# A change to a kernel

A Trainium2 kernel in Tile for eight cores. Each change is traced through the code before it is run; then its result is given, and at the end why.

## The inputs

From the reference program:

~~~python
D_MODEL = 1024
BATCH = 1
SEQ = 2048
DEPTH = 1
EXPAND = 2
D_INNER = EXPAND * D_MODEL
D_SB = D_INNER // 2
D_SSD = D_INNER - D_SB
SB_HEAD_DIM = 64
SB_HEADS = D_SB // SB_HEAD_DIM
SB_BLOCK = 128
SSD_HEAD_DIM = 64
SSD_HEADS = D_SSD // SSD_HEAD_DIM
SSD_GROUPS = 2
SSD_STATE = 128
SSD_CHUNK = 128
CONV_W = 4
CONV_DIM = D_SSD + 2 * SSD_GROUPS * SSD_STATE
D_IN_PROJ = 4 * D_SB + D_SSD + CONV_DIM + SSD_HEADS
EPS = 1e-6
kernel_name = "hymba_stickbreaking_ssd_layer"
_drawn_inputs = setup_float32
def setup_float32(seed: int = 0) -> dict:
    key = jax.random.key(0)
    ks = jax.random.split(key, 14)
    f32 = jnp.float32
    x = jax.random.normal(ks[0], (BATCH, SEQ, D_MODEL), f32)
    norm_w = 1.0 + 0.02 * jax.random.normal(ks[1], (DEPTH, D_MODEL), f32)
    w_in = jax.random.normal(ks[2], (DEPTH, D_MODEL, D_IN_PROJ), f32) * D_MODEL ** -0.5
    q_norm_w = 1.0 + 0.02 * jax.random.normal(ks[3], (DEPTH, SB_HEAD_DIM), f32)
    k_norm_w = 1.0 + 0.02 * jax.random.normal(ks[4], (DEPTH, SB_HEAD_DIM), f32)
    conv_w = jax.random.normal(ks[5], (DEPTH, CONV_W, CONV_DIM), f32) * CONV_W ** -0.5
    conv_b = 0.01 * jax.random.normal(ks[6], (DEPTH, CONV_DIM), f32)
    u = jax.random.uniform(ks[7], (DEPTH, SSD_HEADS), f32)
    dt0 = jnp.exp(u * (math.log(0.1) - math.log(0.001)) + math.log(0.001))
    dt_bias = dt0 + jnp.log(-jnp.expm1(-dt0))
    A_log = jnp.log(jax.random.uniform(ks[8], (DEPTH, SSD_HEADS), f32, minval=1.0, maxval=16.0))
    D_skip = 1.0 + 0.02 * jax.random.normal(ks[9], (DEPTH, SSD_HEADS), f32)
    sb_norm_w = 1.0 + 0.02 * jax.random.normal(ks[10], (DEPTH, D_SB), f32)
    ssd_norm_w = 1.0 + 0.02 * jax.random.normal(ks[11], (DEPTH, D_SSD), f32)
    w_out = jax.random.normal(ks[12], (DEPTH, D_INNER, D_MODEL), f32) * D_INNER ** -0.5
    return {"x": x, "norm_w": norm_w, "w_in": w_in, "q_norm_w": q_norm_w,
            "k_norm_w": k_norm_w, "conv_w": conv_w, "conv_b": conv_b,
            "dt_bias": dt_bias, "A_log": A_log, "D_skip": D_skip,
            "sb_norm_w": sb_norm_w, "ssd_norm_w": ssd_norm_w, "w_out": w_out}
def setup_float32(seed=0):
    import zlib
    import numpy as np
    out = dict(_drawn_inputs(seed))
    spreads = {}
    factors = {'q_norm_w': 8.0,
     'k_norm_w': 8.0,
     'conv_b': 7.279,
     'D_skip': 7.032,
     'sb_norm_w': 5.843,
     'ssd_norm_w': 5.686}
    for name, (base, spread) in spreads.items():
        noise = np.random.default_rng([zlib.crc32(name.encode()), seed]).standard_normal(out[name].shape)
        drawn = base * np.exp(spread * noise) if base else spread * noise
        out[name] = __import__('jax').numpy.asarray(drawn.astype(out[name].dtype))
    for name, factor in factors.items():
        out[name] = (out[name] * factor).astype(out[name].dtype)
    return out
def setup_inputs():
    return {k: jnp.asarray(v).astype(jnp.bfloat16) for k, v in setup_float32(0).items()}
~~~

## The kernel

This version passes the check below.

~~~python
from concourse import bass, mybir
F32 = mybir.dt.float32
BF = mybir.dt.bfloat16
AF = mybir.ActivationFunctionType
ALU = mybir.AluOpType
AX = mybir.AxisListType
EPS = 1e-6
NEG = -29952.0
def input_shard_spec():
    return {}
def hi16(ap):
    names = " ".join("abcd"[i] for i in range(len(ap.shape) - 2))
    v = ap.bitcast(BF)
    return v.rearrange(f"p {names} (f two) -> p {names} f two", two=2)[..., 1]
def kernel(tc, ins, outs):
    nc = tc.nc
    x, w_in, w_out, out = ins["x"], ins["w_in"], ins["w_out"], outs[0]
    PS = bass.MemoryType.PSUM
    groups = [list(range(8))]
    pid = nc.sync.partition_id()
    pid_act = nc.scalar.partition_id()
    NoSync = mybir.DependencyInfo(mybir.DependencyClass.NoSync, mybir.DependencyReason.DATA)
    def after(inst, prev):
        tc.add_manual_dep(inst.ins, prev.ins.name, NoSync, reason="engine order")
    from itertools import cycle
    stream = cycle(range(4))
    from contextlib import ExitStack
    es = ExitStack()
    with es, nc.allow_non_contiguous_dma(reason="small parameter loads"):
        cst = es.enter_context(tc.tile_pool(name="cst", bufs=1))
        per = es.enter_context(tc.tile_pool(name="per", bufs=1))
        ps = es.enter_context(tc.tile_pool(name="ps", bufs=1, space=PS))
        spp = es.enter_context(tc.tile_pool(name="spp", bufs=1))
        lat = spp
        def k2(name, shape, dt=F32):
            return spp.tile(shape, dt, name=name, tag="k2", bufs=6)
        def mmt(name, dt=F32, tag="mm", bufs=3):
            return ps.tile([128, 512 if dt == F32 else 1024], dt, name=name, tag=tag, bufs=bufs)
        st = per.tile([128, 2, 2, 1024], BF, name="st", tag="st", bufs=1)
        xo = st[:, 0]
        LT = 5
        stage = per.tile([128, 12, 1024], BF, name="stage", tag="e3", bufs=1)
        def xload(a, b):
            nc.sync.dma_start(out=stage[:, a:b, :], in_=x[0, a * 128:b * 128, :].rearrange("(T p) d -> p T d", p=128))
        xload(0, 2)
        nc.sync.dma_start(out=xo[:, 0, :], in_=x[0, bass.ds(pid * 128, 128), :])
        nc.scalar.dma_start(out=xo[:, 1, :], in_=x[0, bass.ds(pid_act * 128 + 1024, 128), :])
        ident = cst.tile([128, 128], BF, name="ident")
        nc.gpsimd.memset(ident[:], 0.0)
        nc.gpsimd.affine_select(out=ident[:], in_=ident[:], compare_op=ALU.not_equal, fill=1.0, base=0, pattern=[[-1, 128]], channel_multiplier=1)
        mhalf = cst.tile([128, 8], F32, name="mhalf")
        nc.vector.memset(mhalf[:], -0.5)
        qkw = cst.tile([128, 2], BF, name="qkw")
        hp = cst.tile([128, 3, 2], BF, name="hp")
        nw = cst.tile([128, 8], BF, name="nw")
        nc.sync.dma_start(out=nw[:], in_=ins["norm_w"][0, :].rearrange("(k p) -> p k", p=128))
        W1 = per.tile([128, 8, 386], BF, name="W1", tag="W1", bufs=1)
        W2 = per.tile([128, 8, 256], BF, name="W2", tag="W2", bufs=1)
        W3 = per.tile([128, 8, 192], BF, name="W3", tag="W3", bufs=1)
        grp4 = pid // 4 * 4
        def wload(dst, off):
            n = dst.shape[2]
            return nc.sync.dma_start(out=dst, in_=w_in[0, :, bass.ds(off, n)].rearrange("(k p) c -> p k c", p=128))
        for s in range(3):
            wload(W1[:, :, s * 128:(s + 1) * 128], pid * 128 + s * 1024)
        wload(W1[:, :, 384:386], pid * 2 + 6656)
        xload(2, LT)
        for h in range(2):
            nc.sync.dma_start(out=qkw[h * 64:h * 64 + 64, 0:1], in_=ins["q_norm_w"][0, :].rearrange("(p o) -> p o", o=1))
            nc.sync.dma_start(out=qkw[h * 64:h * 64 + 64, 1:2], in_=ins["k_norm_w"][0, :].rearrange("(p o) -> p o", o=1))
        for i, nm in enumerate(("dt_bias", "A_log", "D_skip")):
            nc.sync.dma_start(out=hp[:, i, :], in_=ins[nm][0:1, bass.ds(pid * 2, 2)].to_broadcast([128, 2]))
        cw = cst.tile([128, 2, 5], BF, name="cw")
        onw = cst.tile([128, 16], BF, name="onw")
        def rsq(dst, src, scale, n):
            a = nc.gpsimd.tensor_scalar(out=dst, in0=src, scalar1=scale, scalar2=EPS, op0=ALU.mult, op1=ALU.add)
            return a, nc.gpsimd.tensor_tensor(out=dst, in0=dst, in1=mhalf[:, 0:n], op=ALU.pow)
        def late_loads(behind):
            ld = []
            ld.append(wload(W3[:, :, 0:128], pid * 128 + 5120))
            ld.append(wload(W3[:, :, 128:160], pid * 32 + 6144))
            ld.append(wload(W3[:, :, 160:192], pid * 32 + 6400))
            for i, rows, off in ((0, slice(0, 128), pid * 128), (1, slice(0, 32), pid * 32 + 1024), (1, slice(32, 64), pid * 32 + 1280)):
                n = rows.stop - rows.start
                ld.append(nc.sync.dma_start(out=cw[rows, i, 0:4], in_=ins["conv_w"][0, :, bass.ds(off, n)].rearrange("w p -> p w")))
                ld.append(nc.sync.dma_start(out=cw[rows, i, 4:5], in_=ins["conv_b"][0, bass.ds(off, n)].rearrange("(p o) -> p o", o=1)))
            for s in range(2):
                ld.append(wload(W2[:, :, s * 128:(s + 1) * 128], pid * 128 + (3 + s) * 1024))
            ld.append(nc.sync.dma_start(out=onw[:, 0:8], in_=ins["sb_norm_w"][0, :].rearrange("(k p) -> p k", p=128)))
            ld.append(nc.sync.dma_start(out=onw[:, 8:16], in_=ins["ssd_norm_w"][0, :].rearrange("(k p) -> p k", p=128)))
            for i in ld:
                tc.add_manual_dep(i.ins, behind.ins.name, mybir.DependencyInfo(mybir.DependencyClass.Sync, mybir.DependencyReason.DATA), reason="behind the all-gather")
        rl = [cst.tile([128, 1], F32, name=f"rl{T}") for T in range(LT)]
        def local(T):
            xt = stage[:, T, :]
            tpp = mmt("tpl", BF)
            for k in range(8):
                nc.tensor.transpose(tpp[:, k * 128:(k + 1) * 128], xt[:, k * 128:(k + 1) * 128], ident[:])
            nc.vector.tensor_tensor(out=stage[:, LT + T, :].rearrange("p (k t) -> p k t", k=8), in0=tpp[:].rearrange("p (k t) -> p k t", k=8),
                                    in1=nw[:].unsqueeze(2).to_broadcast([128, 8, 128]), op=ALU.mult)
            ss = cst.tile([128, 1], F32, name=f"ssl{T}")
            hn = k2("hn", [128, 1024], BF)
            nc.scalar.activation(hn[:], xt, AF.Square, accum_out=ss[:])
            return rsq(rl[T][:], ss[:], 1.0 / 1024, 1)
        hT = [per.tile([128, 8, 8, 128], BF, name=f"hT{p}", tag="big", bufs=2) for p in range(2)]
        hown = [st[:, 1, p, :].rearrange("p (k t) -> p k t", k=8) for p in range(2)]
        pw = local(0)[1]
        for p in range(2):
            ssx = cst.tile([128, 1], F32, name=f"ssx{p}")
            hn = k2("hn", [128, 1024], BF)
            nc.scalar.activation(hn[:], xo[:, p, :], AF.Square, accum_out=ssx[:])
            rx = cst.tile([128, 1], F32, name=f"rx{p}")
            a, b = rsq(rx[:], ssx[:], 1.0 / 1024, 1)
            after(a, pw)
            pw = b
            nc.vector.tensor_scalar(out=hn[:], in0=xo[:, p, :], scalar1=rx[:], scalar2=None, op0=ALU.mult)
            tpp = mmt("tpx", BF)
            for k in range(8):
                nc.tensor.transpose(tpp[:, k * 128:(k + 1) * 128], hn[:, k * 128:(k + 1) * 128], ident[:])
            hw = nc.vector.tensor_tensor(out=hown[p], in0=tpp[:].rearrange("p (k t) -> p k t", k=8),
                                         in1=nw[:].unsqueeze(2).to_broadcast([128, 8, 128]), op=ALU.mult)
            with tc.collective(replica_groups=groups, stream=next(stream), shared_outs=[hT[p][:]], sems=1) as cc:
                (rs,) = cc.sems
                inc = cc.remote_dma_broadcast_einops(hT[p][:].rearrange("p r k t -> p r (k t)"), st[:, 1, p, :], remote_sem=rs, repeat="R p f -> S p R f")
                cc.wait_inc(rs, inc, acquire=[hT[p][:]])
        def h_tile(T, k):
            if T < LT and T not in projected:
                return stage[:, LT + T, k * 128:k * 128 + 128]
            return hT[T // 8][:, T % 8, k, :]
        a, pw1 = local(1)
        after(a, pw)
        pw = pw1
        late_loads(hw)
        ones = cst.tile([128, 128], BF, name="ones")
        nc.vector.memset(ones[:], 1.0)
        nones = cst.tile([128, 128], BF, name="nones")
        nc.vector.memset(nones[:], -1.0)
        ntri = cst.tile([128, 128], BF, name="ntri")
        after(nc.gpsimd.affine_select(out=ntri[:], in_=nones[:], compare_op=ALU.is_gt, fill=0.0, base=0, pattern=[[-1, 128]], channel_multiplier=1), pw)
        zero = cst.tile([128, 128], BF, name="zero")
        nc.vector.memset(zero[:], 0.0)
        sbmask = cst.tile([128, 128], BF, name="sbmask")
        after(nc.gpsimd.affine_select(out=sbmask[:], in_=zero[:], compare_op=ALU.is_gt, fill=NEG, base=0, pattern=[[1, 128]], channel_multiplier=-1), pw)
        sdmask = cst.tile([128, 128], BF, name="sdmask")
        after(nc.gpsimd.affine_select(out=sdmask[:], in_=zero[:], compare_op=ALU.is_ge, fill=NEG, base=0, pattern=[[1, 128]], channel_multiplier=-1), pw)
        onesf = cst.tile([128, 128], F32, name="onesf")
        nc.vector.memset(onesf[:], 1.0)
        triuf = cst.tile([128, 128], F32, name="triuf")
        after(nc.gpsimd.affine_select(out=triuf[:], in_=onesf[:], compare_op=ALU.is_ge, fill=0.0, base=0, pattern=[[1, 128]], channel_multiplier=-1), pw)
        triu = cst.tile([128, 128], BF, name="triu")
        nc.vector.tensor_copy(triu[:], triuf[:])
        qz = [per.tile([128, 2048], BF, name=f"qz{h}") for h in range(2)]
        for h in range(2):
            nc.vector.memset(qz[h][64 - 64 * h:128 - 64 * h, :], 0.0)
        kT = per.tile([128, 2048], BF, name="kT")
        v = per.tile([128, 16, 128], BF, name="v")
        dtr = per.tile([128, 16, 2], F32, name="dtr")
        wqk = cst.tile([128, 1], F32, name="wqk")
        nc.vector.tensor_scalar(out=wqk[:], in0=qkw[:, 0:1], scalar1=qkw[:, 1:2], scalar2=0.125, op0=ALU.mult, op1=ALU.mult)
        projected = set()
        def proj_qkv(T):
            acc = mmt("pqkv")
            for k in range(8):
                nc.tensor.matmul(acc[:, 0:386], lhsT=h_tile(T, k), rhs=W1[:, k, :], start=(k == 0), stop=(k == 7))
            rs_ = k2("raw", [128, 2, 4, 64])
            raw, sq = rs_[:, 0], rs_[:, 1]
            rf = raw.rearrange("p a b -> p (a b)")
            projected.add(T)
            if T < LT:
                nc.scalar.activation(rf, acc[:, 0:256], AF.Copy, scale=rl[T][:])
                nc.scalar.activation(v[:, T, :], acc[:, 256:384], AF.Copy, scale=rl[T][:])
                nc.vector.scalar_tensor_tensor(out=dtr[:, T, :], in0=acc[:, 384:386], scalar=rl[T][:], in1=hp[:, 0, :], op0=ALU.mult, op1=ALU.add)
            else:
                nc.scalar.copy(rf, acc[:, 0:256])
                nc.scalar.copy(v[:, T, :], acc[:, 256:384])
                nc.vector.tensor_tensor(out=dtr[:, T, :], in0=acc[:, 384:386], in1=hp[:, 0, :], op=ALU.add)
            nc.scalar.activation(sq.rearrange("p a b -> p (a b)"), rf, AF.Square)
            ss = cst.tile([128, 4], F32, name="ssq", tag="ssq", bufs=4)
            red = nc.vector.tensor_reduce(ss[:], sq, axis=AX.X, op=ALU.add)
            rq = cst.tile([128, 4], F32, name="rq", tag="rq", bufs=4)
            rsq(rq[:], ss[:], 1.0 / 64, 4)
            def scaled(nxt=None):
                qn = spp.tile([128, 4, 64], BF, name="qn", tag="qn", bufs=4)
                i = nc.vector.tensor_tensor(out=qn[:], in0=raw, in1=rq[:].unsqueeze(2).to_broadcast([128, 4, 64]), op=ALU.mult)
                if nxt is not None:
                    after(i, nxt)
                return qn
            return scaled, red
        def turn_qk(T, qn):
            tq = mmt("tq", BF, tag="mm", bufs=3)
            qf = qn[:].rearrange("p a b -> p (a b)")
            nc.tensor.transpose(tq[:, 0:128], qf[:, 0:128], ident[:])
            nc.tensor.transpose(tq[:, 128:256], qf[:, 128:256], ident[:])
            sl = slice(T * 128, T * 128 + 128)
            for h in range(2):
                hs = slice(64 * h, 64 * h + 64)
                nc.vector.tensor_scalar(out=qz[h][hs, sl], in0=tq[hs, 0:128], scalar1=wqk[hs, :], scalar2=None, op0=ALU.mult)
            nc.scalar.copy(kT[:, sl], tq[:, 128:256])
        xbc_t = per.tile([128, 3, 2048], BF, name="xbc", tag="xbc", bufs=1)
        xbc = [xbc_t[:, i, :] for i in range(3)]
        cwf = cst.tile([128, 2, 5], F32, name="cwf")
        dgs = {}
        def late_constants(behind):
            for i, n in enumerate(NCH):
                after(nc.vector.tensor_copy(cwf[0:n, i, :], cw[0:n, i, :]), behind)
                dgs[i] = spp.tile([128, 4, 128], BF, name="dg", tag="dg", bufs=2)
                for t in range(4):
                    nc.vector.tensor_scalar(out=dgs[i][0:n, t, 0:n], in0=ident[0:n, 0:n], scalar1=cwf[0:n, i, t:t + 1], scalar2=None, op0=ALU.mult)
        U = {}
        NCH = (128, 64)
        conv_out = [xbc[0], None]
        def proj_xbc(i, q4):
            n = NCH[i]
            if q4 == 0:
                if i == 1:
                    if not e3a:
                        e3a.append(per.tile([128, 6, 2048], BF, name="e3a", tag="e3", bufs=1))
                    conv_out[1] = e3a[0][0:64, 0, :]
            acc = mmt("pc")
            for k in range(8):
                nc.tensor.matmul(acc[0:n, :], lhsT=W3[:, k, i * 128:i * 128 + n], rhs=hT[q4 // 2][:, 4 * (q4 % 2):4 * (q4 % 2) + 4, k, :], start=(k == 0), stop=(k == 7))
            u = spp.tile([128, 516], BF, name="U", tag="U", bufs=3)
            if q4 == 0:
                nc.vector.memset(u[0:n, 0:3], 0.0)
            else:
                nc.vector.tensor_copy(u[0:n, 0:3], U[i, q4 - 1][0:n, 512:515])
            (nc.scalar.copy if i else nc.vector.tensor_copy)(u[0:n, 3:515], acc[0:n, :])
            U[i, q4] = u
        ON_DVE = ((0, 0), (0, 1), (0, 2))
        def conv(i, q4):
            n = NCH[i]
            if (i, q4) in ON_DVE:
                u = U[i, q4]
                acc = k2("cva", [128, 512])[:]
                nc.vector.tensor_scalar(out=acc, in0=u[:, 0:512], scalar1=cwf[:, i, 0:1], scalar2=cwf[:, i, 4:5], op0=ALU.mult, op1=ALU.add)
                for t in (1, 2, 3):
                    o = acc if t < 3 else conv_out[i][:, 512 * q4:512 * q4 + 512]
                    nc.vector.scalar_tensor_tensor(out=o, in0=u[:, t:t + 512], scalar=cwf[:, i, t:t + 1], in1=acc, op0=ALU.mult, op1=ALU.add)
                return
            cv = mmt("cv")
            for t in range(4):
                nc.tensor.matmul(cv[0:n, :], lhsT=dgs[i][0:n, t, 0:n], rhs=U[i, q4][0:n, t:t + 512], start=(t == 0), stop=(t == 3))
            co = conv_out[i][:, 512 * q4:512 * q4 + 512]
            if i:
                nc.scalar.activation(co, cv[0:n, :], AF.Identity, bias=cwf[0:n, i, 4:5])
            else:
                nc.vector.tensor_scalar(out=co, in0=cv[0:n, :], scalar1=cwf[0:n, i, 4:5], scalar2=None, op0=ALU.add)
            if (i, q4) == (1, 3):
                share_bc()
        bcd = nc.dram_tensor("bc_all", [512, 2048], BF)
        def share_bc():
            with tc.collective(replica_groups=groups, stream=next(stream), shared_outs=[bcd[:, :]], sems=1) as cc:
                (rs,) = cc.sems
                inc = cc.remote_dma_broadcast_einops(bcd[:, :], conv_out[1], remote_sem=rs, repeat="R p f -> S (R p) f")
                cc.wait_inc(rs, inc, acquire=[bcd[:, :]])
            bv = bcd[:, :].rearrange("(r k p) f -> r k p f", k=2, p=32)
            for k in range(2):
                for r in range(4):
                    nc.sync.dma_start(out=xbc[1 + k][32 * r:32 * r + 32, :], in_=bv[bass.ds(grp4 + r, 1), k, :, :].rearrange("o p f -> (o p) f"))
        zh = per.tile([128, 16, 256], BF, name="zh", tag="st", bufs=1)
        zdone = set()
        def proj_z(T):
            acc = mmt("pz")
            for k in range(8):
                nc.tensor.matmul(acc[:, 0:256], lhsT=h_tile(T, k), rhs=W2[:, k, :], start=(k == 0), stop=(k == 7))
            nc.vector.tensor_copy(zh[:, T, :], acc[:, 0:256])
            zdone.add(T)
        Et = {}
        e3a = []
        def alloc_e(Q):
            if Q == 1:
                if not e3a:
                    e3a.append(per.tile([128, 6, 2048], BF, name="e3a", tag="e3", bufs=1))
                e3_1 = e3a[0][:, 2:4, :]
            if Q == 0:
                e0 = per.tile([128, 2, 1280], BF, name="e0", tag="L1", bufs=1)
            elif Q == 2:
                e2 = per.tile([128, 4, 2048], BF, name="e2", tag="Eo", bufs=1)
            elif Q == 3:
                e3 = per.tile([128, 6, 2048], BF, name="e3", tag="e3", bufs=1)
            for J in range(Q + 1):
                for h in range(2):
                    if Q == 0:
                        Et[Q, J, h] = e0[:, h, :]
                    elif J == Q:
                        Et[Q, J, h] = per.tile([128, 1280], BF, name=f"E{Q}{J}{h}", tag="Ed", bufs=4)[:]
                    elif Q == 1:
                        Et[Q, J, h] = e3_1[:, h, :]
                    elif Q == 3:
                        Et[Q, J, h] = e3[:, 2 * J + h, :]
                    else:
                        Et[Q, J, h] = e2[:, 2 * J + h, :]
        DOFF = [0, 512, 896, 1152]
        def evw(Q, J, h, b):
            if J == Q:
                return Et[Q, J, h][:, DOFF[b]:DOFF[b] + 512 - 128 * b], 128 * b
            return Et[Q, J, h][:, 512 * b:512 * b + 512], 0
        G = {}
        Yd = {}
        class Step:
            def __init__(self, u, Q, j1, h):
                self.u, self.Q, self.j1, self.h = u, Q, j1, h
                self.diag = j1 >= 4 * Q
                self.offs = [max(0, 128 * (j - 4 * Q)) for j in (j1, j1 - 1)]
            def first(self):
                S = spp.tile([128, 1024], F32, name="S", tag="S", bufs=4)
                self.z, self.S = [], []
                at = 0
                Q, h = self.Q, self.h
                for a in range(2):
                    j, off = self.j1 - a, self.offs[a]
                    n = 512 - off
                    z = mmt("z", tag=f"z{self.u % 2}", bufs=2)
                    nc.tensor.matmul(z[:, 0:n], lhsT=kT[:, j * 128:(j + 1) * 128], rhs=qz[h][:, Q * 512 + off:Q * 512 + 512], start=True, stop=True)
                    if self.diag:
                        nc.tensor.matmul(z[:, 0:128], lhsT=ident[:], rhs=sbmask[:], start=False, stop=True, skip_group_check=True)
                    nc.scalar.activation(S[:, at:at + n], z[:, 0:n], AF.Softplus)
                    self.z.append(z)
                    self.S.append(S[:, at:at + n])
                    at += n
                self.out = None
                self.Y = [None, self.S[0]]
                if self.diag:
                    last = self.j1 % 4 == 1
                    if last:
                        self.Y[0] = Yd[Q, h]
                        self.Y[1] = self.grow(Yd[Q, h], self.S[0])
                    if not last or Q > 0:
                        self.out = Yd[Q, h] = self.grow(self.Y[1], self.S[1])
                elif self.j1 > 1:
                    self.out = self.S
            def grow(self, Y, S):
                n = S.shape[1]
                Y2 = k2("Y", [128, 512])
                nc.gpsimd.tensor_copy(Y2[:, 0:128], S[:, 0:128])
                nc.gpsimd.tensor_tensor(out=Y2[:, 128:n], in0=Y, in1=S[:, 128:n], op=ALU.add)
                return Y2[:, 0:n]
            def second(self):
                for a in range(2):
                    z, S, Y = self.z[a], self.S[a], self.Y[a]
                    n = S.shape[1]
                    nc.tensor.matmul(z[:, 0:n], lhsT=ntri[:], rhs=hi16(S), start=False, stop=True, skip_group_check=True)
                    if Y is not None:
                        nc.tensor.matmul(z[:, n - Y.shape[1]:n], lhsT=nones[:], rhs=hi16(Y), start=False, stop=True, skip_group_check=True)
                    j = self.j1 - a
                    nc.vector.tensor_tensor(out=evw(self.Q, j // 4, self.h, j % 4)[0], in0=z[:, 0:n], in1=S, op=ALU.subtract)
        def carry(Q, J, Ys):
            cs = mmt("cs", tag="cs", bufs=1)
            for h in range(2):
                src = Ys[h] if isinstance(Ys[h], list) else [Ys[h]]
                for i in range(4):
                    for n, y in enumerate(src):
                        nc.tensor.matmul(cs[:, h * 4 + i:h * 4 + i + 1], lhsT=hi16(y[:, i * 128:(i + 1) * 128]), rhs=ones[:, 0:1], start=(n == 0), stop=(n == len(src) - 1))
            if J == 2 * Q:
                G[Q] = cst.tile([128, 6, 8], F32, name=f"R{Q}")
                nc.vector.tensor_copy(G[Q][:, J - 1, :], cs[:, 0:8])
            else:
                nc.vector.tensor_tensor(out=G[Q][:, J - 1, :], in0=cs[:, 0:8], in1=G[Q][:, J, :], op=ALU.add)
        def gates(Q):
            while not zdone.issuperset(range(4 * Q, 4 * Q + 4)):
                fill.pop(0)[1]()
            z4 = zh[:, 4 * Q:4 * Q + 4, :]
            nc.scalar.activation(z4, z4, AF.Silu)
        def silu_xbc(i, hf):
            xb = xbc[i][:, 1024 * hf:1024 * hf + 1024]
            nc.scalar.activation(xb, xb, AF.Silu)
        grecv = [[lat.tile([128, 8, 2, 64], BF, name=f"gr{i}{p}") for p in range(2)] for i in range(2)]
        PAIR = {0: (0, 0), 1: (0, 1), 2: (1, 0), 3: (1, 1)}
        def exchange(i, Q, gsend):
            p, q = PAIR[Q]
            dst = grecv[i][p][:, :, q, :]
            with tc.collective(replica_groups=groups, stream=next(stream), shared_outs=[dst], sems=1) as cc:
                (rs,) = cc.sems
                inc = cc.remote_dma_broadcast_einops(dst, gsend[:], remote_sem=rs, rearrange="R p S f -> S p R f")
                cc.wait_inc(rs, inc, acquire=[dst])
        def send4(i, g, Q, cp=nc.vector.tensor_copy):
            tp = mmt("tg", BF, tag="mm", bufs=3)
            for a in range(4):
                nc.tensor.transpose(tp[:, a * 128:(a + 1) * 128], g[:, a, :], ident[:])
            gsend = lat.tile([128, 8, 64], BF, name="gs", tag="gs", bufs=2)
            cp(gsend[:].rearrange("p a b -> p (a b)"), tp[:, 0:512])
            exchange(i, Q, gsend)
        oacc, Gq = {}, {}
        def exp_g(Q):
            if Q > 0:
                Gq[Q] = cst.tile([128, 6, 2, 4], F32, name=f"G{Q}")
                nc.scalar.activation(Gq[Q][:, 0:2 * Q].rearrange("p a b c -> p (a b c)"), G[Q][:, 0:2 * Q, :].rearrange("p a b -> p (a b)"), AF.Exp, scale=-1.0)
        def exp_e(Q, J, h):
            E = Et[Q, J, h]
            nc.scalar.activation(E, E, AF.Exp)
        def pv(Q, J, half):
            o = mmt("o")
            ov = o[:].rearrange("p (i h d) -> p i h d", i=4, h=2)
            for i in range(4):
                for h in range(2):
                    bs = [b for b in half if J < Q or b <= i]
                    for n, b in enumerate(bs):
                        e, off = evw(Q, J, h, b)
                        nc.tensor.matmul(ov[:, i, h, :], lhsT=e[:, i * 128 - off:i * 128 - off + 128], rhs=v[:, 4 * J + b, 64 * h:64 * h + 64],
                                         start=(n == 0), stop=(n == len(bs) - 1))
            gb = Gq[Q][:, 2 * J + half[0] // 2, :, :].rearrange("p h i -> p i h").unsqueeze(3).to_broadcast([128, 4, 2, 64]) if J < Q else None
            if Q == 3 and J == Q:
                nc.vector.tensor_tensor(out=oacc[Q][:], in0=ov, in1=oacc[Q][:], op=ALU.add)
            elif Q not in oacc and J < Q:
                oacc[Q] = lat.tile([128, 4, 2, 64], F32, name="oacc", tag="oacc", bufs=3)
                nc.vector.tensor_tensor(out=oacc[Q][:], in0=ov, in1=gb, op=ALU.mult)
            elif J == Q:
                oacc[Q] = lat.tile([128, 4, 2, 64], F32, name="oacc", tag="oacc", bufs=3)
                nc.vector.tensor_copy(oacc[Q][:], ov)
            else:
                acc = oacc[Q]
                tmp = k2("otmp", [128, 4, 2, 64])
                nc.vector.tensor_tensor(out=tmp[:], in0=ov, in1=gb, op=ALU.mult)
                (nc.vector if Q == 3 and J < 1 else nc.gpsimd).tensor_tensor(out=acc[:], in0=acc[:], in1=tmp[:], op=ALU.add)
        def pv_list(Q):
            r = [(0.9, lambda: pv(Q, Q, (0, 1, 2, 3)))]
            for J in range(Q - 1, -1, -1):
                for half in ((2, 3), (0, 1)):
                    r.append((0.6, lambda J=J, half=half: pv(Q, J, half)))
            return r
        def attn_end(Q):
            g = lat.tile([128, 4, 128], BF, name="gsb", tag="gb", bufs=1)
            gi = nc.vector.tensor_tensor(out=g[:], in0=oacc[Q][:].rearrange("p i h d -> p i (h d)"), in1=zh[:, 4 * Q:4 * Q + 4, 0:128], op=ALU.mult)
            if Q == 3:
                ahead.append(gi)
            return lambda: send4(0, g, Q)
        dts = per.tile([128, 32], F32, name="dts")
        ab = cst.tile([128, 2], F32, name="ab")
        dtb = dts[:].rearrange("p (a b) -> p a b", b=2)
        dA = lat.tile([128, 16, 2], F32, name="dA")
        dAh = lat.tile([128, 32], BF, name="dAh")
        dAl = lat.tile([128, 32], BF, name="dAl")
        acs = lat.tile([128, 32], F32, name="acs")
        ea = lat.tile([128, 16, 2], F32, name="ea")
        de = lat.tile([128, 16, 2], F32, name="de")
        dec = lat.tile([128, 16, 2], F32, name="dec")
        diagD = cst.tile([128, 128], BF, name="diagD")
        state = lat.tile([128, 128], F32, name="state")
        fl = lambda t: t[:].rearrange("p a b -> p (a b)")
        nab = cst.tile([128, 2], F32, name="nab")
        def ssd_da():
            nc.vector.tensor_tensor(out=dA[:], in0=dtb, in1=nab[:].unsqueeze(1).to_broadcast([128, 16, 2]), op=ALU.mult)
            nc.vector.tensor_copy(dAh[:], fl(dA))
            nc.vector.tensor_tensor(out=dAl[:], in0=fl(dA), in1=dAh[:], op=ALU.subtract)
        def ssd_setup():
            a1 = mmt("a1", tag="cs", bufs=1)
            nc.tensor.matmul(a1[:, 0:32], lhsT=triuf[:], rhs=fl(dA), start=True, stop=True)
            a2 = mmt("a2")
            nc.tensor.matmul(a2[:, 0:32], lhsT=onesf[:], rhs=fl(dA), start=True, stop=True)
            nc.vector.tensor_copy(acs[:], a1[:, 0:32])
            nc.vector.tensor_tensor(out=fl(de), in0=a2[:, 0:32], in1=acs[:], op=ALU.subtract)
            nc.vector.tensor_copy(fl(dec), a2[:, 0:32])
            for h in range(2):
                hsl = slice(64 * h, 64 * h + 64)
                nc.vector.tensor_scalar(out=diagD[:, hsl], in0=ident[:, hsl], scalar1=hp[:, 2, h:h + 1], scalar2=None, op0=ALU.mult)
            nc.gpsimd.memset(state[:], 0.0)
            def decays():
                nc.scalar.activation(fl(de), fl(de), AF.Exp)
                nc.scalar.activation(fl(ea), acs[:], AF.Exp)
                nc.scalar.activation(fl(dec), fl(dec), AF.Exp)
            return decays
        Lt, wts, xds = {}, {}, {}
        La = [per.tile([128, 4, 2, 2, 128], BF, name=f"L{i}", tag=f"W{1 + 2 * i}", bufs=1) for i in range(0)]
        def ssd_seg(p2):
            c2 = 2 * p2
            if p2 % 4 == 0:
                La.append(per.tile([128, 4, 2, 2, 128], BF, name=f"L{p2 // 4}", tag=("W1", "L1")[p2 // 4], bufs=1))
            ar = mmt("ar")
            for a in range(4):
                ch = c2 * 2 + a
                sl = ar[:, a * 128:(a + 1) * 128]
                nc.tensor.matmul(sl, lhsT=dAh[:, ch:ch + 1].to_broadcast([128, 128]), rhs=triu[:], start=True, stop=False)
                nc.tensor.matmul(sl, lhsT=dAl[:, ch:ch + 1].to_broadcast([128, 128]), rhs=triu[:], start=False, stop=False)
                nc.tensor.matmul(sl, lhsT=ident[:], rhs=sdmask[:], start=False, stop=True)
            seg = k2("seg", [128, 4, 128])
            nc.vector.tensor_tensor(out=seg[:], in0=ar[:].rearrange("p (a t) -> p a t", a=4), in1=acs[:, c2 * 2:c2 * 2 + 4].unsqueeze(2).to_broadcast([128, 4, 128]), op=ALU.subtract)
            Lt[p2] = La[p2 // 4][:, p2 % 4], seg
        def ssd_exp(p2):
            L, seg = Lt[p2]
            nc.scalar.activation(L.rearrange("p c h t -> p (c h t)"), seg[:].rearrange("p a t -> p (a t)"), AF.Exp)
        def ssd_a(p2):
            cb = mmt("cb")
            for a in range(2):
                cs = slice((2 * p2 + a) * 128, (2 * p2 + a) * 128 + 128)
                nc.tensor.matmul(cb[:, a * 128:a * 128 + 128], lhsT=xbc[1][:, cs], rhs=xbc[2][:, cs], start=True, stop=True)
            wt = lat.tile([128, 2, 2, 128], BF, name="wt", tag="wt", bufs=3)
            cbs = lat.tile([128, 2, 128], BF, name="cbs", tag="cbs", bufs=1)
            nc.scalar.copy(cbs[:].rearrange("p c t -> p (c t)"), cb[:, 0:256])
            nc.vector.tensor_tensor(out=wt[:], in0=cbs[:].unsqueeze(2).to_broadcast([128, 2, 2, 128]), in1=Lt[p2][0], op=ALU.mult)
            tp = mmt("tx", BF, tag="mm", bufs=3)
            for a in range(2):
                cs = slice((2 * p2 + a) * 128, (2 * p2 + a) * 128 + 128)
                nc.tensor.transpose(tp[:, a * 128:a * 128 + 128], xbc[0][:, cs], ident[:])
                nc.tensor.transpose(tp[:, 256 + a * 128:384 + a * 128], xbc[1][:, cs], ident[:])
            dt2 = dtb[:, 2 * p2:2 * p2 + 2, :].rearrange("p a b -> p (a b)").unsqueeze(2).to_broadcast([128, 4, 64])
            de2 = de[:, 2 * p2:2 * p2 + 2, :].rearrange("p a b -> p (a b)").unsqueeze(2).to_broadcast([128, 4, 64])
            xdt = lat.tile([128, 4, 64], BF, name="xdt", tag="xdt", bufs=3)
            nc.vector.tensor_tensor(out=xdt[:], in0=tp[:, 0:256].rearrange("p (h d) -> p h d", d=64), in1=dt2, op=ALU.mult)
            bt = lat.tile([128, 256], BF, name="bt", tag="bt", bufs=2)
            nc.scalar.copy(bt[:], tp[:, 256:512])
            xde = lat.tile([128, 4, 64], BF, name="xde", tag="xde", bufs=2)
            nc.gpsimd.tensor_tensor(out=xde[:], in0=xdt[:], in1=de2, op=ALU.mult)
            wts[p2] = wt, xdt, bt, xde
        gss = {}
        stbs = {}
        def ssd_s(p2):
            wt, xdt, bt, xde = wts[p2]
            st = mmt("st")
            for a in range(2):
                if 2 * p2 + a < 15:
                    nc.tensor.matmul(st[:, a * 128:a * 128 + 128], lhsT=bt[:, a * 128:a * 128 + 128], rhs=xde[:, 2 * a:2 * a + 2, :].rearrange("p h d -> p (h d)"), start=True, stop=True)
            sts = lat.tile([128, 2, 128], F32, name="sts", tag="sts", bufs=1)
            cp = nc.scalar.copy
            if p2 < 7:
                cp(sts[:].rearrange("p a b -> p (a b)"), st[:, 0:256])
            else:
                cp(sts[:, 0, :], st[:, 0:128])
            for a in range(2):
                c = 2 * p2 + a
                stb = lat.tile([128, 128], BF, name="stb", tag="stb", bufs=6)
                nc.gpsimd.tensor_copy(stb[:], state[:])
                stbs[c] = stb
                if c < 15:
                    s2 = state[:].rearrange("p (h d) -> p h d", h=2)
                    nc.gpsimd.tensor_tensor(out=s2, in0=s2, in1=dec[:, c, :].unsqueeze(2).to_broadcast([128, 2, 64]), op=ALU.mult)
                    nc.gpsimd.tensor_tensor(out=state[:], in0=state[:], in1=sts[:, a, :], op=ALU.add)
        def ssd_b(p2):
            wt, xdt, bt, xde = wts[p2]
            yy = mmt("yy")
            yd, yo = yy[:, 0:256], yy[:, 256:512]
            for a in range(2):
                c = 2 * p2 + a
                cs = slice(c * 128, c * 128 + 128)
                y = yd[:, a * 128:a * 128 + 128]
                nc.tensor.matmul(y, lhsT=xbc[0][:, cs], rhs=diagD[:], start=True, stop=True)
                for h in range(2):
                    nc.tensor.matmul(y[:, 64 * h:64 * h + 64], lhsT=wt[:, a, h, :], rhs=xdt[:, 2 * a + h, :], start=False, stop=True, skip_group_check=True)
                nc.tensor.matmul(yo[:, a * 128:a * 128 + 128], lhsT=xbc[2][:, cs], rhs=stbs[c][:], start=True, stop=True)
            c2 = 2 * p2
            y1 = k2("y1", [128, 4, 64])
            y1f = y1[:].rearrange("p a d -> p (a d)")
            nc.vector.tensor_tensor(out=y1[:], in0=yo.rearrange("p (a d) -> p a d", d=64), in1=ea[:, c2:c2 + 2, :].rearrange("p a b -> p (a b)").unsqueeze(2).to_broadcast([128, 4, 64]), op=ALU.mult)
            nc.vector.tensor_tensor(out=y1f, in0=yd, in1=y1f, op=ALU.add)
            Q, half = divmod(p2, 2)
            if half == 0:
                gss[Q] = lat.tile([128, 4, 128], BF, name="gssd", tag="g", bufs=2)
            g = gss[Q][:, 2 * half:2 * half + 2, :]
            nc.gpsimd.tensor_tensor(out=g, in0=y1f.rearrange("p (a b) -> p a b", a=2), in1=zh[:, c2:c2 + 2, 128:256], op=ALU.mult)
        wo = [None, None]
        xrs = [None]
        def load_wo():
            xr = per.tile([128, 2, 1024], BF, name="xr", tag="W2", bufs=1)
            xrs[0] = xr
            for Q, (p, q) in PAIR.items():
                nc.sync.dma_start(out=xr[64 * q:64 * q + 64, p, :], in_=x[0, bass.ds(pid * 64 + Q * 512, 64), :])
            for i in range(2):
                wo[i] = per.tile([128, 8, 1024], BF, name=f"wo{i}", tag="big", bufs=2)
            for m in (*range(8, 16), *range(8)):
                w = wo[m // 8][:, m % 8, :]
                nc.sync.dma_start(out=w, in_=w_out[0, m * 128:(m + 1) * 128, :])
        def squares(src):
            sq = k2("sqg", [128, src.shape[1], src.shape[2] * (src.shape[3] if len(src.shape) > 3 else 1)], BF)
            dst = sq[:] if len(src.shape) == 3 else sq[:].rearrange("p s (q t) -> p s q t", q=2)
            return sq, nc.vector.tensor_tensor(out=dst, in0=src, in1=src, op=ALU.mult)
        def rnorm(sq, hs, name):
            sp = mmt("ssg", tag="cs", bufs=1)
            for s in range(8):
                nc.tensor.matmul(sp[hs, 0:1], lhsT=sq[:, s, :], rhs=ones[:, 0:1], start=(s == 0), stop=(s == 7))
            r = cst.tile([128, 1], F32, name=name)
            nc.vector.tensor_copy(r[hs, :], sp[hs, 0:1])
            nc.gpsimd.tensor_scalar(out=r[hs, :], in0=r[hs, :], scalar1=1.0 / 1024, scalar2=EPS, op0=ALU.mult, op1=ALU.add)
            nc.gpsimd.tensor_tensor(out=r[hs, :], in0=r[hs, :], in1=mhalf[hs, 0:1], op=ALU.pow)
            return r
        ahead = []
        def prep(i, g, fresh, pool):
            sq, si = squares(g)
            wb = onw[:, 8 * i:8 * i + 8].unsqueeze(2)
            g3 = g if len(g.shape) == 3 else g.rearrange("p s q t -> p s (q t)")
            gw = k2("gw", [128, 8, g3.shape[2]], BF)[:] if fresh else g3
            for a in ((0, 4), (4, 8)) if fresh and pool else ((0, 8),):
                ss = slice(*a)
                gwi = (nc.gpsimd if pool else nc.vector).tensor_tensor(out=gw[:, ss], in0=g3[:, ss], in1=wb[:, ss].to_broadcast([128, a[1] - a[0], g3.shape[2]]), op=ALU.mult)
            if not fresh:
                ahead.append(si)
            elif not pool:
                ahead.append(gwi)
            return sq, gw
        def half(i, pr, hs, base, out, name, done=None):
            sq, gw = pr
            rr = []
            def piece(n):
                ns = NS[n]
                op = mmt("op", tag="mm", bufs=3)
                for s in range(8):
                    nc.tensor.matmul(op[hs, :], lhsT=gw[:, s], rhs=wo[i][:, s, ns], start=(s == 0), stop=(s == 7))
                if n == 0 and not rr:
                    rr.append(rnorm(sq, hs, name))
                stt = nc.vector.scalar_tensor_tensor(out=out[hs, ns], in0=op[hs, :], scalar=rr[0][hs, :], in1=base[hs, ns], op0=ALU.mult, op1=ALU.add)
                while ahead:
                    after(stt, ahead.pop())
                if done:
                    done(ns)
            if name != "rd0":
                rr.append(rnorm(sq, hs, name))
            piece(0)
            return lambda: piece(1)
        def share(ob, Qs, ns):
            p, q0 = PAIR[Qs[0]]
            if p not in shared:
                shared[p] = per.tile([128, 8, 1024], BF, name=f"ofull{p}", tag=("Eo", "e3")[p], bufs=1)
            ofull = shared[p][:, :, ns]
            P = slice(64 * q0, 64 * q0 + 64 * len(Qs))
            dst = ofull[P]
            with tc.collective(replica_groups=groups, stream=next(stream), shared_outs=[dst], sems=1) as cc:
                (rs,) = cc.sems
                inc = cc.remote_dma_broadcast_einops(dst, ob[P, ns], remote_sem=rs, repeat="R p f -> S p R f")
                cc.wait_inc(rs, inc, acquire=[dst])
            for Q in Qs:
                hs = slice(64 * PAIR[Q][1], 64 * PAIR[Q][1] + 64)
                nc.sync.dma_start(out=out[0, Q * 512:Q * 512 + 512, ns].rearrange("(s t) d -> t s d", t=64), in_=ofull[hs])
        shared = {}
        NS = [slice(0, 512), slice(512, 1024)]
        ALL = slice(0, 128)
        pre = {}
        def prep_q(Q):
            p, q = PAIR[Q]
            pre[0, Q] = prep(0, grecv[0][p][:, :, q, :], Q == 3, Q != 3)
        def prep_p(i, p):
            pre[i, p] = prep(i, grecv[i][p][:], p == 0, True)
        def half_ssd(p):
            t = per.tile([128, 1024], F32, name=f"ot{p}", tag=("W3", "L1")[p], bufs=1)
            return t, half(1, pre.pop((1, p)), ALL, xrs[0][:, p, :], t, f"rd{p}")
        def half_sb(p, t):
            ob = ob_[0][:, p, :]
            return half(0, pre.pop((0, 0)), ALL, t, ob, f"rb{p}", lambda ns: share(ob, (0, 1), ns))
        def half_sb_q(Q, t, ob):
            p, q = PAIR[Q]
            return half(0, pre.pop((0, Q)), slice(64 * q, 64 * q + 64), t, ob, f"rq{Q}", lambda ns: share(ob, (Q,), ns))
        fill = []
        credit = [0.0]
        tq_wait, cv_wait = [], []
        def pull(budget):
            credit[0] += budget
            while fill and credit[0] > 0:
                c, f = fill.pop(0)
                f()
                credit[0] -= c
            credit[0] = min(credit[0], 0.0)
        def drain():
            while fill:
                fill.pop(0)[1]()
            credit[0] = 0.0
        sc_wait = []
        def scale_next(red=None):
            if sc_wait:
                T, f = sc_wait.pop(0)
                tq_wait.append((T, f(red)))
        def qkv_piece(T):
            f, red = proj_qkv(T)
            scale_next(red)
            if T == 6:
                late_constants(red)
            sc_wait.append((T, f))
            if len(tq_wait) > 2:
                turn_qk(*tq_wait.pop(0))
        def turn_next():
            if not tq_wait:
                scale_next()
            if tq_wait:
                turn_qk(*tq_wait.pop(0))
        def xbc_piece(i, q4):
            proj_xbc(i, q4)
            if cv_wait:
                c = cv_wait.pop(0)
                fill.insert(0, (0.0 if c in ON_DVE else 1.05, lambda c=c: conv(*c)))
            cv_wait.append((i, q4))
        u0 = [0]
        def attend(Q, step):
            alloc_e(Q)
            steps = []
            for j1 in range(4 * Q + 3, 0, -2):
                for h in range(2):
                    steps.append(Step(u0[0], Q, j1, h))
                    u0[0] += 1
            steps[0].first()
            pend = None
            for u, sp in enumerate(steps):
                pull(step(u) if callable(step) else step)
                if u + 1 < len(steps):
                    steps[u + 1].first()
                sp.second()
                if pend:
                    carry(*pend)
                    pend = None
                J = sp.j1 // 2
                if sp.h == 1 and 0 < J <= 2 * Q:
                    pend = (Q, J, [steps[u - 1].out, sp.out])
                    if not sp.diag:
                        carry(*pend)
                        pend = None
        def exps(Q, J):
            for h in range(2):
                exp_e(Q, J, h)
                pull(1.15 if J == Q else 1.8)
        with tc.manual_schedule(engines={mybir.EngineType.PE, mybir.EngineType.Activation}):
            def turns(T1):
                while tq_wait and tq_wait[0][0] <= T1:
                    turn_next()
            def do(c, f):
                fill.append((c, f))
            for T in range(7):
                qkv_piece(T)
                if T + 2 < LT:
                    local(T + 2)
            nc.scalar.activation(ab[:], hp[:, 1, :], AF.Exp)
            nc.vector.tensor_scalar(out=nab[:], in0=ab[:], scalar1=-1.0, scalar2=None, op0=ALU.mult)
            for T in range(7, 11):
                do(1.7, lambda T=T: qkv_piece(T))
            attend(0, 1.9)
            drain()
            xb = [(2.1, lambda c=(i, q4): xbc_piece(*c)) for i in (1, 0) for q4 in range(4)]
            for T in range(11, 16):
                do(1.7, lambda T=T: qkv_piece(T))
            fill += xb[0:3]
            attend(1, 1.9)
            turns(11)
            fill += xb[3:5]
            for T in range(6):
                do(1.06, lambda T=T: proj_z(T))
                if T < 4:
                    do(0.15, turn_next)
            attend(2, 1.0)
            while tq_wait or sc_wait:
                fill.pop(0)[1]()
            nc.scalar.activation(dts[:], dtr[:].rearrange("p a b -> p (a b)"), AF.Softplus)
            ssd_da()
            fill += xb[5:]
            do(1.05, lambda: conv(*cv_wait.pop(0)))
            exp_g(1)
            exp_g(2)
            ends = {}
            p0, p1, p2_ = pv_list(0), pv_list(1), pv_list(2)
            decays = ssd_setup()
            exps(0, 0)
            exps(1, 1)
            fill[0:0] = p0
            exps(1, 0)
            decays()
            fill[0:0] = p1[:1]
            fill[2:2] = p1[1:2]
            fill[4:4] = p1[2:3]
            for p2 in range(2):
                ssd_seg(p2)
            exps(2, 2)
            for J in (1, 0):
                exps(2, J)
                for p2 in range(4 - 2 * J, 6 - 2 * J):
                    ssd_seg(p2)
                for p2 in range(2 - 2 * J, 4 - 2 * J):
                    ssd_exp(p2)
                    pull(0.5)
            for p2 in range(6, 8):
                ssd_seg(p2)
            for p2 in range(4, 8):
                ssd_exp(p2)
                pull(0.5)
            zs = [(1.06, lambda T=T: proj_z(T)) for T in range(6, 16)]
            for a in range(5):
                fill += [p2_[a], zs.pop(0)]
            fill += zs
            ends = {}
            def end(Q):
                ends[Q] = attn_end(Q)
            for i, hf in ((1, 0), (2, 0), (1, 1), (2, 1)):
                silu_xbc(i, hf)
                pull(0.9)
            for Q in range(2):
                gates(Q)
                pull(0.9)
            for hf in range(2):
                while cv_wait:
                    fill.pop(0)[1]()
                silu_xbc(0, hf)
                pull(0.9)
            do(0.0, lambda: end(0))
            do(0.3, lambda: ends[0]())
            do(0.0, lambda: end(1))
            do(0.3, lambda: ends[1]())
            gates(2)
            gates(3)
            drain()
            load_wo()
            order = []
            for p2 in range(9):
                if p2 < 8:
                    order.append((0.55, lambda p2=p2: ssd_a(p2)))
                if p2 > 0:
                    order.append((0.25, lambda p2=p2: ssd_s(p2 - 1)))
                if p2 > 1:
                    order.append((0.6, lambda p2=p2: ssd_b(p2 - 2)))
                    if p2 in (4, 6):
                        order.append((0.3, lambda Q=p2 // 2 - 2: send4(1, gss[Q], Q, nc.scalar.copy)))
            order.append((0.6, lambda: ssd_b(7)))
            ts, ob_, later_ = {}, {}, {}
            def hd(p):
                ts[p], later_[1, p] = half_ssd(p)
            def alloc_ob():
                ob_[0] = per.tile([128, 2, 1024], BF, name="obs", tag="W1", bufs=1)
            def hq(Q):
                later_[0, Q] = half_sb_q(Q, ts[1], ob_[0][:, 1, :])
            def hb():
                later_[0, 4] = half_sb(0, ts[0])
            fill += order[:2]
            do(0.0, lambda: end(2))
            fill += order[2:4]
            do(0.3, lambda: ends[2]())
            fill += order[4:23]
            do(0.0, alloc_ob)
            fill += order[23:]
            do(0.3, lambda: send4(1, gss[2], 2, nc.scalar.copy))
            do(0.0, lambda: prep_p(1, 0))
            do(0.0, lambda: prep_p(0, 0))
            do(0.3, lambda: send4(1, gss[3], 3, nc.scalar.copy))
            attend(3, lambda u: 0.25 if u < 4 else 1.0)
            drain()
            pvs = [f for c, f in pv_list(3)]
            def run(*fs):
                for f in fs:
                    f()
            exp_g(3)
            for J in (2, 1, 0, 3):
                exp_e(3, J, 0)
                exp_e(3, J, 1)
            hd(0)
            hb()
            run(*pvs[1:3])
            prep_p(1, 1)
            prep_q(2)
            later_[1, 0]()
            later_[0, 4]()
            run(*pvs[3:5])
            run(*pvs[5:7])
            run(pvs[0])
            e3_ = attn_end(3)
            hd(1)
            e3_()
            hq(2)
            later_[1, 1]()
            prep_q(3)
            later_[0, 2]()
            hq(3)
            later_[0, 3]()
~~~

## The check

Each version is built for the chip and then run in the instruction-level simulator with its race detector on. The run must end, and the outputs must be finite and agree with the reference within bounds. A version can fail by a data race, a semaphore race, a deadlock, NaN or inf, wrong values, a read of memory that it has not written, or a refusal by the build. The simulator fills memory that was never written with NaN and refuses most reads of bytes that still belong to an earlier tile. Tile gives a tile its slot at its first write; tiles of one tag take their slots in the order in which the code first writes them, while other ready work may be reordered; a deadlock over slots is found when the kernel is built.

## Change 1, to the kernel above

~~~diff
--- before.py
+++ after.py
@@ -723,20 +723,25 @@
                 do(1.7, lambda T=T: qkv_piece(T))
             fill += xb[0:3]
             attend(1, 1.9)
+            decays = []
+            def deltas():
+                while tq_wait or sc_wait:
+                    turn_next()
+                nc.scalar.activation(dts[:], dtr[:].rearrange("p a b -> p (a b)"), AF.Softplus)
+                ssd_da()
+                exp_g(1)
             turns(11)
             fill += xb[3:5]
             for T in range(6):
                 do(1.06, lambda T=T: proj_z(T))
                 if T < 4:
                     do(0.15, turn_next)
+                if T == 3:
+                    do(0.0, deltas)
             attend(2, 1.0)
-            while tq_wait or sc_wait:
-                fill.pop(0)[1]()
-            nc.scalar.activation(dts[:], dtr[:].rearrange("p a b -> p (a b)"), AF.Softplus)
-            ssd_da()
+            assert not (tq_wait or sc_wait)
             fill += xb[5:]
             do(1.05, lambda: conv(*cv_wait.pop(0)))
-            exp_g(1)
             exp_g(2)
             ends = {}
             p0, p1, p2_ = pv_list(0), pv_list(1), pv_list(2)
@@ -777,15 +782,13 @@
             for Q in range(2):
                 gates(Q)
                 pull(0.9)
+            rest = fill[:]
+            fill[:] = [(0.0, lambda: end(0))] + rest[:2] + [(0.3, lambda: ends[0]()), (0.0, lambda: end(1))] + rest[2:4] + [(0.3, lambda: ends[1]())] + rest[4:]
             for hf in range(2):
                 while cv_wait:
                     fill.pop(0)[1]()
                 silu_xbc(0, hf)
                 pull(0.9)
-            do(0.0, lambda: end(0))
-            do(0.3, lambda: ends[0]())
-            do(0.0, lambda: end(1))
-            do(0.3, lambda: ends[1]())
             gates(2)
             gates(3)
             drain()
~~~

### Trace

**Step 1. Hunks.**
- Hunk 1 (after `attend(1, 1.9)`) adds `decays = []` and the function `deltas`. It holds the turns of leftover tiles, the Softplus from `dtr` into `dts`, `ssd_da()` (writes `dA`, `dAh`, `dAl`) and `exp_g(1)` (writes `Gq[1]`).
- In the `for T in range(6)` loop, `do(0.0, deltas)` is queued after the fourth `turn_next`.
- After `attend(2, 1.0)` the pop loop, the Softplus, `ssd_da()` and the inline `exp_g(1)` go, and an assert replaces the loop.
- Hunk 2 moves the four `end(0)`, `ends[0]`, `end(1)`, `ends[1]` entries nearer the front of `fill`. It touches `gb` (bufs 1), `gs` (bufs 2), the `mm` PSUM tag and `grecv[0][0]`. No shape changes.

**Step 2. What do the wait lists hold when `turns(11)` runs?** `qkv_piece(T)` moves the previous tile from `sc_wait` to `tq_wait`, appends T to `sc_wait`, and turns one tile if `len(tq_wait) > 2`. After T=0: `sc`=[0]. After T=1: `tq`=[0], `sc`=[1]. After T=3: tile 0 is turned, `tq`=[1,2], `sc`=[3]. In general `tq`=[T-2,T-1], `sc`=[T]. After T=15: `tq`=[13,14], `sc`=[15], and tiles 0 to 12 are turned. `turns(11)` does nothing, since 13 > 11. `attend(2)` reads `kT` and `qz` of tiles 0 to 11, all turned. That much is sound.

**Step 3. How much credit does `attend(1, 1.9)` spend?** `drain()` sets `credit[0] = 0.0` first. The steps are j1 = 7, 5, 3, 1 with two heads, so 8 pulls give 15.2. The queue holds five pieces of 1.7 (8.5) and `xb[0:3]` at 2.1 each. `xb` starts with i=1, so these are (1,0), (1,1), (1,2). The second piece inserts `conv(1,0)` at 1.05, since (1,0) is not in `ON_DVE`; the third inserts `conv(1,1)`.
Cumulative cost: 8.5, 10.6, 12.7, 13.75, 15.85. The piece (1,2) is popped because 13.75 < 15.2, and then the loop stops. The credit is -0.65 and `fill` is [`conv(1,1)`]. All five `qkv_piece` entries have run, so `dtr` is complete.

**Step 4. Does `deltas` run inside `attend(2, 1.0)`?** The queue is then: `conv(1,1)` 1.05; `xb[3]` = (1,3) 2.1, which inserts `conv(1,2)` 1.05; `xb[4]` = (0,0) 2.1, which inserts `conv(1,3)` 1.05; z0 1.06; turn 0.15; z1; turn; z2; turn; z3; turn; `deltas` 0.0; z4; z5.
The steps are j1 = 11, 9, 7, 5, 3, 1 with two heads, so 12 pulls give 12.0. With -0.65 carried in, the total is 11.35.
Cumulative cost: 1.05, 3.15, 4.20, 6.30, 7.35, z0 8.41, turn 8.56, z1 9.62, turn 9.77, z2 10.83, turn 10.98, z3 12.04.
First pull: credit 0.35, `conv(1,1)` popped, -0.70. A middle one, pull 8: total 7.35, consumption about 7.35, so z0 falls here or one pull later by rounding, which does not change the end. Pull 11: total 10.35; z2 is popped at 9.77, reaching 10.83. Pull 12: total 11.35; the third turn goes to 10.98, z3 goes to 12.04, and `while fill and credit[0] > 0` ends at -0.69.
Left in `fill`: the fourth turn, `deltas`, z4, z5. Reaching `deltas` would need a total above 12.19; only 11.35 was given.

**Step 5. Does the assert catch this?** The three turns that ran did tile 13, tile 14, and then, with `tq_wait` empty, `scale_next()` and tile 15. Both lists are empty, so `assert not (tq_wait or sc_wait)` holds. It tests the turns and not whether `deltas` ran, so it lets the trace go on.

**Step 6. Who writes `dA` before its first read?** After the assert come `fill += xb[5:]`, the conv entry, `exp_g(2)`, the lists, and then `decays = ssd_setup()`, with no `pull` or pop between. `exp_g(2)` reads `G[2]`, filled by the carries of `attend(2)`, which is sound.
`ssd_setup` issues at once `nc.tensor.matmul(a1[:, 0:32], lhsT=triuf[:], rhs=fl(dA), ...)` and the same with `onesf`. The only writer of `dA` is `nc.vector.tensor_tensor(out=dA[:], in0=dtb, ...)` in `ssd_da`, now called only from `deltas`. In the passing code `ssd_da()` stood inline above this call. Now `deltas` first comes out of `fill` in `exps(0, 0)`, at `pull(1.15 ...)`, which is later.
Dependencies follow program order, so the matmuls have no producer to wait for; the later write would only be ordered behind them. `dA` is a `lat` tile with a name of its own, so nothing else gives it contents. The matmuls read a tile that was never written.

**Step 7. What else follows from that?** `acs`, `de` and `dec` come from `a1` and `a2`, so NaN would spread into `decays()` and the SSD half if the read itself were let through. `dAh` and `dAl` are first read in `ssd_seg(0)`, after the `exps` pulls that run `deltas`, so those are written in time. `Gq[1]` is first read in `pv(1, 0, ...)`, inserted later still, and is also in time. The new `decays = []` is overwritten by `ssd_setup()` before `decays()` is called.

**Step 8. Hunk 2.** `gates(0)` and `gates(1)` pop until z tiles 0 to 7 are done, so `zh` is written before `end(0)` and `end(1)`. `p0` and the `p1` entries sit at the front of `fill` long before this point, so `oacc[0]` and `oacc[1]` exist. In the new list `ends[0]()` comes before `end(1)`, so the single `gb` slot is read by its transposes before the next first write. `while cv_wait` still finds conv entries further down. No fault shows here.

**Step 9. Forecast.** The first fault met is the read of `dA` by the `ssd_setup` matmuls before any write. It is fixed by credit arithmetic when the kernel is traced, so it holds on every schedule. NaN in the output would be a consequence of it. The expected report is a read of memory never written.

Verdict before the run: it reads memory that it has not written, or goes out of bounds (chance of passing: 4 in 100).

### Result

The version read memory that it had not written, or went out of bounds.

~~~text
concourse.bass_interp.WorkerFailure: Worker process crashed during simulation: 1 (exit code 1), 2 (exit code 1), 3 (exit code 1), 4 (exit code 1), 5 (exit code 1), 6 (exit code 1), 7 (exit code 1), 8 (exit code 1)
Worker 1 raised RuntimeError: Attempt to read data for sbuf tensor dA_277 (id: 59) accessed memory that's uninitialized
(The other workers' errors are in this exception's `raised`, and on stderr.)
~~~

## Trying a fix

Step 6 of the trace found this fault: the message's `dA_277` is the tile `dA`, read by the two `ssd_setup` matmuls while its writer `ssd_da` sits in the unpopped `deltas` entry that step 4 counts. The repair queues `deltas` behind the third turn, at 10.98 of 11.35.

~~~diff
--- before.py
+++ after.py
@@ -737,5 +737,5 @@
                 if T < 4:
                     do(0.15, turn_next)
-                if T == 3:
+                if T == 2:
                     do(0.0, deltas)
             attend(2, 1.0)
~~~

Pull 12 reaches `deltas` with 0.37 of credit left, after the turn of tile 15, so `dA`, `dts` and `Gq[1]` are written inside `attend(2, 1.0)`. Its cost is 0.0, so z3 still runs and every later pop keeps its place. No tile is added, and both carries of `G[1]` are already issued. What remains is a fault in the moved `end` entries that the crash hid; a recount finds their inputs ready. Chance of passing: 86 in 100.

The patched version passed the check.

The run confirms that with `deltas` behind the third turn the read of `dA` finds its data and the moved `end` entries pass with it; it does not test that hunk alone, and the patched version was not run on a chip. The patch cures the fault. It gives up the place behind the fourth turn and still rests on 0.37 of credit. The assert tests only the two wait lists; it could instead be a loop that pops `fill` until `deltas` has run.

## Why change 1 failed

The rule comes from the code: a tile's producer must be traced before its reader. Before the change `ssd_da()` stood inline ahead of `ssd_setup()`, so no sum of credit could put it later.

A chip would compute wrong values (not run): the matmuls would take stale SBUF bytes into `acs`, `de` and `dec`, and the later write could not mend them.

The trace in hindsight. The forecast was right, and by the real cause. Steps 4 and 6 decided it, and their sums hold on a recount, as does the count of three turns in step 5.

Step 8 is false where it says "`while cv_wait` still finds conv entries further down". The pulls from `exps(0, 0)` through `exps(2, 1)` empty `fill`, with the remaining xbc pieces and the closing conv entry in it, before z6 is queued, so `cv_wait` is already empty and that loop runs no trip. The pulls after `silu_xbc` then run z6 and z7, so `gates(0)` and `gates(1)` find their tiles done and pop nothing. The conclusion that `zh` is written before `end(0)` and `end(1)` is right, but not by that mechanism.

The first result settles that the read itself is refused, before NaN can spread as step 7 considered. The pass of the patched version shows that no second fault lay behind it for this check.

To carry over. When an inline producer is moved into a queue drained by a cost budget, add up the costs ahead of it and compare them with the credit given before the first inline reader. An assert on other lists does not show that the producer ran.
